# A change to a kernel

A Trainium2 kernel in Tile. Each change is traced through the code before it is run; then its result is given, and at the end why.

## The inputs

From the reference program:

~~~python
D_MODEL = 1024
BATCH = 1
SEQ = 512
DEPTH = 1
CHUNK = 64
D_MIX = D_MODEL
GROUP_W = D_MIX // 4
EPS = 1e-6
SB_HEADS = 4
SB_HEAD_DIM = GROUP_W // SB_HEADS
SB_BLOCK = 128
RG_WIDTH = GROUP_W
RG_BLOCKS = 4
RG_BLOCK_DIM = RG_WIDTH // RG_BLOCKS
RG_CONV = 4
RG_C = 8.0
HG_HEADS = 4
HG_DK = GROUP_W // HG_HEADS
HG_DV = GROUP_W // HG_HEADS
M2_HEADS = 4
M2_HEAD_DIM = GROUP_W // M2_HEADS
M2_GROUPS = 2
M2_STATE = 128
M2_CONV = 4
M2_CONV_DIM = GROUP_W + 2 * M2_GROUPS * M2_STATE
N_EXPERTS = 32
TOP_K = 4
D_FF = D_MODEL
SWIGLU_LIMIT = 7.0
SWIGLU_ALPHA = 1.702
MOE_BLOCK = 128
IN_WIDTHS = ([GROUP_W] * 3
             + [GROUP_W] * 2
             + [GROUP_W] * 4
             + [GROUP_W, M2_CONV_DIM, M2_HEADS])
D_IN = sum(IN_WIDTHS)
kernel_name = "hybrid_sb_rglru_hgrn2_ssd_moe"
_first_inputs = setup_inputs
_narrow_inputs = setup_inputs
~~~

The reference program's inputs, by name, type and shape:

~~~text
x: float32 [1, 512, 1024]
norm_mix_g: float32 [1, 1024]
w_in: float32 [1, 1024, 3332]
sb_norm_g: float32 [1, 256]
rg_conv_w: float32 [1, 4, 256]
rg_conv_b: float32 [1, 256]
rg_wa: float32 [1, 4, 64, 64]
rg_ba: float32 [1, 256]
rg_wx: float32 [1, 4, 64, 64]
rg_bx: float32 [1, 256]
rg_lambda: float32 [1, 256]
rg_norm_g: float32 [1, 256]
hg_lower_bounds: float32 [1, 256]
hg_norm_g: float32 [1, 256]
m2_conv_w: float32 [1, 4, 768]
m2_conv_b: float32 [1, 768]
m2_dt_bias: float32 [1, 4]
m2_a_log: float32 [1, 4]
m2_d: float32 [1, 4]
m2_norm_g: float32 [1, 256]
w_out: float32 [1, 1024, 1024]
norm_ffn_g: float32 [1, 1024]
router_w: float32 [1, 1024, 32]
router_b: float32 [1, 32]
moe_w_gu: float32 [1, 32, 1024, 2048]
moe_b_gu: float32 [1, 32, 2048]
moe_w_down: float32 [1, 32, 1024, 1024]
moe_b_down: float32 [1, 32, 1024]
final_norm_g: float32 [1024]
~~~

## The kernel

This version passes the check below. Parts that the changes do not touch are left out, as marked.

~~~python
import concourse.bass as bass
import concourse.tile as tile
from concourse import mybir
from concourse.bass import ds
from concourse.masks import make_identity
from concourse._compat import with_exitstack
from contextlib import ExitStack
from itertools import islice
import concourse._compat as _compat
def _quiet(msg, *args, **kwargs):
    pass
_compat.warn_once_per_call_stack = _quiet
# ... lines 13 to 17 left out
FR = mybir.dt.float32r
BF = mybir.dt.bfloat16
# ... lines 20 to 22 left out
OP = mybir.AluOpType
PSUM = bass.MemoryType.PSUM
T, D, KD, NT = 512, 1024, 8, 4
EPS = 1e-6
T4 = 17
PAR = [("sb_norm_g", 2), ("rg_conv_w", 8), ("rg_conv_b", 2), ("rg_ba", 2), ("rg_bx", 2),
       ("rg_lambda", 2), ("rg_norm_g", 2), ("hg_lower_bounds", 2), ("hg_norm_g", 2), ("m2_conv_w", 24),
       ("m2_conv_b", 6), ("m2_norm_g", 2), ("norm_ffn_g", 8)]
NE, NHV = 32, 14
LIMIT, ALPHA = 7.0, 1.702
# ... lines 33 to 39 stand in the diff
    nc.vector.tensor_copy(c["identb"], ident[0:64, 0:64])
    it = ra.tile([128, 192], I32, name="it_i")
    nc.gpsimd.iota(it, pattern=[[1, 192]], base=0, channel_multiplier=0)
    iota = c["iota"] = keep.tile([128, 192], F32, name="iota")
    nc.gpsimd.tensor_copy(iota, it)
    pi = keep.tile([128, 1], I32, name="pi_i")
    nc.gpsimd.iota(pi, pattern=[[0, 1]], base=0, channel_multiplier=1)
    pc = c["pc"] = keep.tile([128, 8], F32, name="pc")
# ... lines 48 to 50 left out
    p32 = keep.tile([128, 1], I32, name="p32")
# ... lines 52 to 63 left out
    of = c["onef"] = keep.tile([128, 128], F32, name="onef")
    nc.gpsimd.memset(of, 1.0)
    tris = ra.tile([128, 128], F32, name="tris")
    nc.gpsimd.affine_select(tris, of, pattern=[[1, 128]], compare_op=OP.is_gt, fill=0.0, base=0, channel_multiplier=-1)
    c["trib"] = keep.tile([128, 128], BF, name="trib")
    nc.gpsimd.tensor_copy(c["trib"], tris)
    c["tri3"] = keep.tile([32, 3, 32], F32, name="tri3")
    nc.gpsimd.tensor_copy(c["tri3"], tris[0:32, None, 0:32].to_broadcast([32, 3, 32]))
    c["rb"] = keep.tile([128, NE], F32, name="rb")
    nc.sync.dma_start(c["rb"], a["router_b"].to_broadcast([128, NE]))
    c["gB"] = ra.tile([128, D], F32, name="gB")
    nc.sync.dma_start(c["gB"], a["norm_ffn_g"].to_broadcast([128, D]))
# ... lines 76 to 94 stand in the diff
        g.tensor_copy(bgu[:, cols], b)
        g.tensor_tensor(b, b, bgu[:, cols], op=OP.subtract)
        g.tensor_copy(bgu[32:64, cols], b[32:64, :])
# ... lines 98 to 106 stand in the diff
    if q < 8:
        nc.sync.dma_start(w, a["moe_w_gu"][0, esl, 128 * q:128 * q + 128, :].rearrange("e p f -> p (e f)"))
    else:
        q -= 8
        src = a["moe_w_down"][0, esl, 256 * q:256 * q + 256, :].rearrange("e (p j) f -> p (e j) f", j=2)
        nc.sync.dma_start(w.rearrange("p (j f) -> p j f", j=2), src)
    return w
def moe_prefetch(nc, ring, a):
    return [moe_chunk(nc, ring, a, None, q) for q in range(RING)]
class Router:
    def __init__(r, tc, a, acc, mp, tb, ra, c, hg, s2p):
        r.s2p = s2p
        r.hg = hg
        r.tc, r.nc, r.a, r.acc, r.mp, r.tb, r.ra, r.c = tc, tc.nc, a, acc, mp, tb, ra, c
# ... lines 121 to 130 left out
        rt = tb
# ... lines 132 to 145 left out
    def bank(r):
        return r.mp.tile([128, 512], F32, name="m")
    def rstd_a(r, o, i_, scale):
        r.nc.scalar.activation(o, i_, AF.Ln, bias=r.eps, scale=scale)
        r.nc.scalar.activation(o, o, AF.Exp, scale=-0.5)
    def rstd_b(r, o, i_, scale, tmp):
        nc = r.nc
        nc.vector.tensor_scalar(i_, i_, scale, EPS, op0=OP.mult, op1=OP.add)
# ... lines 154 to 157 left out
    def tile(r, i):
        nc, c = r.nc, r.c
        h = r.acc[:, i, :]
        hT = r.ra.tile([128, KD, 128], F32, name="hT")
        hg = r.hg[:, 1024 * (i % 2):1024 * (i % 2) + 1024]
# ... lines 163 to 168 left out
                nc.tensor.transpose(p[:, 128 * k:128 * k + 128], h[:, 512 * b + 128 * k:512 * b + 128 * k + 128], c["ident"])
# ... lines 170 to 175 left out
        nc.scalar.activation(xh, h, AF.Square, accum_out=r.ssq[:, i:i + 1])
# ... lines 177 to 197 left out
        nc.scalar.activation(xh, hg, AF.Copy, scale=ri)
# ... lines 199 to 209 left out
    def tables(r):
        nc, c, rt = r.nc, r.c, r.tb
# ... lines 212 to 218 left out
        pt = r.bank()
        for i in range(NT):
            nc.tensor.transpose(pt[0:32, 128 * i:128 * i + 128], r.pm[:, i, :], c["ident"])
        sc = r.sc = rt.tile([96, 8], F32, name="sc")
# ... lines 223 to 228 left out
        PM = r.PM = rt.tile([96, NTB], F32, name="PM")
# ... lines 230 to 241 left out
    def more(r):
        nc, c, rt = r.nc, r.c, r.tb
        pc, iota, pk, PM, sc = c["pc"], c["iota"], r.pk, r.PM, r.sc
        cnt, kc, rank, cap, ov, nb, st, t0 = (sc[:, i:i + 1] for i in range(8))
# ... lines 246 to 258 left out
        nc.vector.tensor_scalar(t0, rank, 1.0, 32.0, op0=OP.is_equal, op1=OP.mult)
        nc.vector.scalar_tensor_tensor(cap, cap, 64.0, t0, op0=OP.add, op1=OP.add)
# ... lines 261 to 304 left out
        nc.vector.tensor_tensor(r.posP[:, :, 32:64], p[:, 0:128].rearrange("p (i r) -> p i r", r=32),
                                ob[:, None, :].to_broadcast([128, NT, 32]), op=OP.subtract)
        yield
    def bdown(r):
        nc = r.nc
        for i in range(NT):
            ps_ = [r.bank(), r.bank()]
            for dh in range(2):
                nc.tensor.matmul(ps_[dh], r.gmT[:, 128 * i:128 * i + 128], r.c["bd"][:, 512 * dh:512 * dh + 512],
                                 start=True, stop=True)
            for dh in range(2):
                o = r.acc[:, i, 512 * dh:512 * dh + 512]
# ... lines 317 to 323 stand in the diff
    def bank():
        return mp.tile([128, 512], F32, name="m")
    sp = ctx.enter_context(tc.tile_pool(name="sp", bufs=3))
    wk = rt.wk = ctx.enter_context(tc.tile_pool(name="wk", bufs=1))
    class Unit:
        def __init__(u, col, heavy, base=0):
            u.heavy, u.base, u.n, u.col = heavy, base, 128 if heavy else 32 if base else 64, col
            if col is not None:
                u.pos = posP[:, :, col:col + 1]
                u.gate = gatP[:, :, col:col + 1]
                u.sel = PMb[:, col:col + 1]
# ... lines 335 to 381 left out
    def bias(us):
# ... lines 383 to 389 left out
                    nc.tensor.matmul(u.h[q], bl, c["bgu"][:, 512 * q:512 * q + 512], start=True, stop=False)
# ... lines 391 to 400 left out
                    nc.tensor.matmul(u.h[q], bl, c["bgu"][:, 512 * q:512 * q + 512], start=True, stop=False)
    def gemm1(us, chunk, pre, k):
        W = chunk(k)
# ... lines 404 to 414 left out
    def act_a(u, x):
        if x == 0:
            u.av = wk.tile([128, 1024], F32, name="av")
# ... lines 418 to 439 left out
        for t_ in range(4):
# ... lines 441 to 453 left out
    def gemm2(us, chunk, pre, f):
        W = down_tile(chunk, f)
        for u in us:
# ... lines 457 to 461 left out
            elif u.base:
                if f == 1:
                    act_t(u, 0, None)
                if f % 2:
                    for j in range(2):
                        W = down_tile(chunk, f - 1 + j)
                        for dh in range(2):
                            o = 64 * j + 32 * dh
                            nc.tensor.matmul(u.y[0][o:o + 32, :], u.aT[:, j, f // 2, :], W[:, 512 * dh:512 * dh + 512],
                                             start=f == 1, stop=f == KD - 1)
            else:
                for dh in range(2):
                    nc.tensor.matmul(u.y[0][64 * dh:64 * dh + 64, :], u.aT[:, 2 * (f // 4) + f % 2, (f // 2) % 2, :],
# ... lines 475 to 481 stand in the diff
                dh, j = x % 2, x // 2 * 64
                parts.append((dh, slice(j + n * dh, j + n * dh + n), slice(j + n - n * dh, j + 2 * n - n * dh)))
            for dh, s_, o_ in parts:
                nc.scalar.activation(u.yS[s_, dh, :], u.y[0][s_, :], AF.Copy)
            for dh, s_, o_ in parts:
                nc.vector.tensor_tensor(u.yS[o_, dh, :], u.y[0][s_, :], u.yS[s_, dh, :].bitcast(F32), op=OP.subtract)
            return
        n = len(u.y)
        u.yH = wk.tile([128, n, 512], FR, name="yH")
        u.yL = wk.tile([128, n, 512], FR, name="yL")
# ... lines 492 to 494 left out
    def combine(u):
        p = bank()
        nc.tensor.matmul(p, u.idc.to_broadcast([NTB, 128]), posT, start=True, stop=True)
        S = s2p.tile([128, T], FR, tag="s2", name="S")
        sc = pc[:, 0:1] if u.heavy else pc[:, 2:3] if u.base else pc[:, 1:2]
        nc.vector.tensor_scalar(S, p, sc, None, op0=OP.is_equal)
# ... lines 501 to 522 left out
        for _ in range(n):
# ... lines 524 to 583 left out
    def loader(n):
        got = dict(enumerate(first)) if n == 0 else {}
        reg = None
        if n:
            col = seq[n][0].col
# ... lines 589 to 642 left out
    def final(after=None):
# ... lines 644 to 648 left out
        for j in range(0, NT, 2):
# ... lines 650 to 652 left out
                o = wk.tile([128, D], F32, tag="av", name="fsq")
                nc.scalar.activation(o, acc[:, i, :], AF.Square, accum_out=fs[:, i:i + 1])
            v, ri, t_ = (fs[:, 4 * x + j:4 * x + j + 2] for x in range(3))
            rt.rstd_a(ri, v, 1.0 / D)
            ws.append((j, v, ri, t_))
        for j, v, ri, t_ in ws:
# ... lines 659 to 694 left out
def tile_kernel(ctx, tc, a, out):
    nc = tc.nc
    idp = ctx.enter_context(tc.tile_pool(name="idp", bufs=1))
    mp = ctx.enter_context(tc.tile_pool(name="mp", bufs=4, space=PSUM))
# ... lines 699 to 701 left out
    const = br_es.enter_context(tc.tile_pool(name="const", bufs=1))
    ps_es = mix_es.enter_context(ExitStack())
    ps = ps_es.enter_context(tc.tile_pool(name="ps", bufs=4, space=PSUM))
    proj_es = mix_es.enter_context(ExitStack())
    pre = ExitStack()
    prep = pre.enter_context(tc.tile_pool(name="prep", bufs=1))
    uw = proj_es.enter_context(tc.tile_pool(name="uw", bufs=1, side="right"))
    wst = proj_es.enter_context(tc.tile_pool(name="wst", bufs=3, side="right"))
    ctx.enter_context(tc.manual_schedule())
    def pbank():
        return ps.tile([128, 512], F32, name="p")
    def mbank():
        return mp.tile([128, 512], F32, name="m")
# ... lines 715 to 723 stand in the diff
            c0 = blocks[len(loaded)]
            w = wst.tile([128, KD, 260], F32, name="wnat")
            nc.sync.dma_start(w[:, :, 0:256], a["w_in"][0, :, c0:c0 + 256].rearrange("(k p) c -> p k c", p=128))
            if c0 == 512:
                nc.sync.dma_start(w[:, :, 256:260], a["w_in"][0, :, 3328:3332].rearrange("(k p) c -> p k c", p=128))
            loaded.append(w)
    for _ in range(3):
        load_block()
    prow = const.tile([128, 128], F32, name="prow")
    pcol = {}
    npar = 0
    for name, n in PAR:
        src = a[name]
        if len(src.shape) == 3:
            src = src.rearrange("o k (r p) -> (o k r) p", p=128)
        else:
            src = src.rearrange("o (r p) -> (o r) p", p=128)
        nc.sync.dma_start(prow[npar:npar + n, :], src)
        pcol[name] = npar
# ... lines 743 to 746 left out
    dcol = const.tile([128, 2], F32, name="dcol")
    for ti in range(2):
        for hh in range(2):
            h = 2 * ti + hh
            nc.sync.dma_start(dcol[64 * hh:64 * hh + 64, ti:ti + 1], a["m2_d"][0:1, h:h + 1].to_broadcast([64, 1]))
    wab = const.tile([128, 4, 128], F32, name="wab")
    ident = idp.tile([128, 128], F32, name="ident")
# ... lines 754 to 756 left out
    tiny_t = const.tile([128, 1], F32, name="tiny_t")
    nc.gpsimd.memset(tiny_t, 2.0 ** -62)
    nc.gpsimd.memset(wab, 0.0)
    for ti in range(2):
        for hh in range(2):
# ... lines 762 to 774 left out
    for i in range(NT):
# ... lines 776 to 779 left out
        nc.scalar.activation(ri, ri, AF.Exp, scale=-0.5)
        xs.append(prep.tile([128, D], F32, name="xs", bufs=4))
# ... lines 782 to 844 left out
    def fill(n=1):
        for _ in range(n):
            next(filler, None)
    raw = {}
    def to_raw(name, sl, scale=None):
        def f(s):
            if name not in raw:
                raw[name] = t4(name)
            if scale is None:
                nc.scalar.activation(raw[name][:, sl, :], s.p, AF.Copy)
            else:
                nc.scalar.activation(raw[name][:, sl, :], s.p, AF.Copy, scale=scale)
        return f
# ... lines 858 to 868 left out
    def v_dt(s):
        if "va" not in raw:
            raw["va"] = t4("va")
        nc.scalar.activation(raw["va"].rearrange("p i (b c) -> p (i b) c", b=2)[:, s.tok, :], s.p[:, 0:256], AF.Copy)
        nc.vector.tensor_tensor(dtr[:, s.tok, :], s.p[:, 256:260], dtb[:, 0, :], op=OP.add)
    def v_i(s):
        if "vi" not in raw:
            raw["vi"] = t4("vi")
        nc.scalar.activation(raw["vi"].rearrange("p i (b c) -> p (i b) c", b=2)[:, s.tok, :], s.p[:, 0:256], AF.Copy)
    def add(block, *evacs):
        for j, e in enumerate(evacs):
            items.append(Item(block, j, e, j if len(evacs) == 4 else None))
# ... lines 881 to 888 stand in the diff
    add(8, to_raw("bg", 0), to_raw("bg", 1))
    add(9, to_raw("zg", 0), to_raw("zg", 1))
    for x in range(3):
        add(10 + x, *(conv_to(f"xc{x}", j, j, "m2_conv_w", 6, "m2_conv_b", 2 * x + j) for j in range(2)))
    for k in range(KD):
        if k == 1:
            pk.append(pbank())
# ... lines 896 to 898 left out
        nc.scalar.activation(uH[:, k, :], pk[k], AF.Copy, scale=g)
# ... lines 900 to 904 left out
    blk64 = const.tile([128, 128], F32, name="blk64")
# ... lines 906 to 911 left out
    restart = const.tile([128, T], F32, name="restart")
# ... lines 913 to 922 left out
        for lv in (0, 1, 2, 3, 4):
# ... lines 924 to 930 left out
    mixp = br_es.enter_context(tc.tile_pool(name="mixp", bufs=1))
    def t4(name):
        return mixp.tile([128, 2, T], F32, tag="t4", bufs=T4, name=name)
    def t2(name):
        return mixp.tile([128, T], F32, tag="t2", bufs=4, name=name)
# ... lines 936 to 942 left out
    par = const.tile([128, npar], F32, name="par")
    nc.vector.tensor_copy(par, pps[:, :npar])
    gcol = idp.tile([128, KD], F32, name="gcol")
    nc.vector.tensor_copy(gcol, par[:, pcol["norm_ffn_g"]:pcol["norm_ffn_g"] + KD])
    def col(name, j):
        return par[:, pcol[name] + j:pcol[name] + j + 1]
# ... lines 949 to 954 left out
    def a_z(u):
        i, hp, W = u["i"], u["hp"], u["W"]
        u["p"] = []
        for hh in range(2):
# ... lines 959 to 965 left out
        for hh in range(2):
# ... lines 967 to 969 left out
    def a_keep(u):
        W = u["W"]
# ... lines 972 to 976 left out
        nc.scalar.activation(ee, ee, AF.Ln, bias=1.0)
        nc.vector.tensor_scalar(u["cc"][:, :, :W], zz, 0.0, None, op0=OP.max)
    def a_scan(u):
        for hh in range(2):
# ... lines 981 to 992 left out
        for hh in range(2):
# ... lines 994 to 1002 left out
    def side(g, n=1):
        for _ in range(n):
            if next(g, "end") == "end":
                return
    mH = mixtp.tile([128, KD, T], FR, name="mH")
    mL = mixtp.tile([128, KD, T], FR, name="mL")
    def norm_out(os, mats, cnt, gname, k0, gates=None, bank=mbank):
        sqs = []
        for o in os:
            sqs.append(t2("sq"))
            nc.scalar.activation(sqs[-1], o, AF.Square)
        yield
        for j, o in enumerate(os):
            if not (mats == "all" and j):
                p = bank()
                if mats == "all":
                    for q, sq in enumerate(sqs):
                        nc.tensor.matmul(p, ones, sq, start=q == 0, stop=q == len(sqs) - 1)
                else:
                    nc.tensor.matmul(p, mats, sqs[j], start=True, stop=True)
                yield
                rr = t2("rr")
                nc.scalar.activation(rr, p, AF.Ln, bias=eps_t, scale=1.0 / cnt)
                nc.scalar.activation(rr, rr, AF.Exp, scale=-0.5)
            m = t2("mm")
            nc.vector.scalar_tensor_tensor(m, o, col(gname, j), rr, op0=OP.mult, op1=OP.mult)
            if gates is not None:
                nc.vector.tensor_tensor(m, m, gates[j], op=OP.mult)
# ... lines 1031 to 1036 stand in the diff
        u = A[n]
        if n < 7:
            a_z(A[n + 1])
        a_keep(u)
        fill(2)
        a_scan(u)
        if n < 7:
            a_evac(A[n + 1])
        a_exp(u)
# ... lines 1046 to 1056 stand in the diff
            for hh in range(2):
# ... lines 1058 to 1075 stand in the diff
        lx = par[:, c:c + 2]
        nc.vector.scalar_tensor_tensor(lam[:, 0, :], lx, -1.0, lx, op0=OP.mult, op1=OP.min)
        nc.scalar.activation(lam[:, 0, :], lam[:, 0, :], AF.Exp)
        w, dw, z0 = (mixp.tile([128, 2], F32, name=f"lw{i}") for i in range(3))
        l = lam[:, 1, :]
        nc.vector.tensor_scalar(w, lam[:, 0, :], 1.0, None, op0=OP.add)
        nc.scalar.activation(l, w, AF.Ln)
# ... lines 1083 to 1087 left out
        nc.vector.reciprocal(dw, dw)
        nc.vector.tensor_tensor(l, l, dw, op=OP.mult)
        nc.vector.tensor_tensor(l, l, lam[:, 0, :], op=OP.mult)
        nc.vector.tensor_scalar(w, lx, 0.0, -1.0, op0=OP.min, op1=OP.mult)
        nc.vector.tensor_tensor(l, l, w, op=OP.add)
        nc.vector.tensor_scalar(lam[:, 2, :], l, 8.0, None, op0=OP.mult)
# ... lines 1094 to 1165 stand in the diff
        nc.gpsimd.memset(tt_, 0.0)
    def c_dec(lv):
        ex = t2("ex").rearrange("p (i b) -> p i b", i=2)
        ey = t2("ey").rearrange("p (i b) -> p i b", i=2)
        if lv == 0:
            ev = lambda t_: t_.rearrange("p i (b two) -> p i b two", two=2)
            nc.scalar.activation(ex, ev(cf)[:, :, :, 1], AF.Exp)
            nc.scalar.activation(ey, ev(cf)[:, :, :, 1], AF.Exp, scale=-1.0)
        else:
            m = 1 << lv
            bl = lambda t_: t_.rearrange("p i (b j) -> p (i b) j", j=2 * m)
            dd = t4("dd")
            G_ = bl(cG)
            nc.vector.tensor_tensor(bl(dd), G_, G_[:, :, m - 1:m].to_broadcast([128, T // m, 2 * m]), op=OP.subtract)
            nc.scalar.activation(ex.rearrange("p i (b j) -> p (i b) j", j=m), bl(dd)[:, :, m:], AF.Exp)
            nc.scalar.activation(ey.rearrange("p i (b j) -> p (i b) j", j=m), bl(dd)[:, :, :m], AF.Exp, scale=-1.0)
        return ex, ey
    def c_qk(lv, ex, ey):
        if lv == 0:
            ev = lambda t_: t_.rearrange("p i (b two) -> p i b two", two=2)
            nc.gpsimd.tensor_copy(ev(Q)[:, :, :, 0], ev(cq)[:, :, :, 0])
            nc.gpsimd.tensor_copy(ev(K)[:, :, :, 0], ev(ck)[:, :, :, 0])
            nc.vector.tensor_tensor(ev(Q)[:, :, :, 1], ev(cq)[:, :, :, 1], ex, op=OP.mult)
            nc.vector.tensor_tensor(ev(K)[:, :, :, 1], ev(ck)[:, :, :, 1], ey, op=OP.mult)
        else:
            m = 1 << lv
            bl = lambda t_: t_.rearrange("p i (b j) -> p (i b) j", j=2 * m)
            nc.vector.tensor_tensor(bl(Q)[:, :, m:], bl(cq)[:, :, m:], ex.rearrange("p i (b j) -> p (i b) j", j=m), op=OP.mult)
            nc.vector.tensor_tensor(bl(K)[:, :, :m], bl(ck)[:, :, :m], ey.rearrange("p i (b j) -> p (i b) j", j=m), op=OP.mult)
    def c_mm(lv):
        out_ = []
        for cp in range(2):
            for hh in range(2):
                p = pbank()
                pv = p.rearrange("p (x t) -> p x t", t=128)
                b = 64 * hh
                for c2 in range(2):
                    for ti in range(2):
                        t0 = 128 * (2 * cp + c2)
                        nc.tensor.matmul(pv[:, 2 * c2 + ti, :], K[b:b + 64, ti, t0:t0 + 128], Q[b:b + 64, ti, t0:t0 + 128],
                                         start=True, stop=True)
                out_.append((sc[hh][:, cp], pv))
        return out_
    def c_post(lv, out_):
        for dst, pv in out_:
            if lv == 0:
                nc.vector.tensor_tensor(dst, pv, lvm[0][:, None, :].to_broadcast([128, 4, 128]), op=OP.mult)
            elif lv <= 4:
                nc.vector.copy_predicated(dst, lvm[lv][:, None, :].to_broadcast([128, 4, 128]), pv)
            elif lv == 5:
                nc.scalar.activation(dst[0:32, :, 32:64], pv[0:32, :, 32:64], AF.Copy)
                nc.scalar.activation(dst[64:96, :, 96:128], pv[64:96, :, 96:128], AF.Copy)
            else:
                nc.scalar.activation(dst[0:64, :, 64:128], pv[0:64, :, 64:128], AF.Copy)
# ... lines 1220 to 1222 left out
    def d_small():
# ... lines 1224 to 1226 left out
        nA = dtb[:, 2, :]
# ... lines 1228 to 1249 left out
        nc.vector.tensor_tensor(rem, tot, cs, op=OP.subtract)
        nc.vector.tensor_tensor(rem2[:, 0:12], rem[:, 0:12], tot[:, 4:16], op=OP.add)
        nc.vector.tensor_tensor(rem3[:, 0:8], rem2[:, 0:8], tot[:, 8:16], op=OP.add)
        yield
        p = mbank()
        nc.tensor.transpose(p[:16, 0:128], cs, ident)
# ... lines 1256 to 1297 stand in the diff
                             start=True, stop=True)
        yield
        for j in range(NT):
            nc.vector.tensor_scalar(LO(h, j, 0, 128), pr[:, 128 * j:128 * j + 128], cs[:, 4 * j + h:4 * j + h + 1], 0.0,
                                    op0=OP.subtract, op1=OP.min)
        for j in range(NT):
            for i in range(j + 1, NT):
                bias = (rem, rem2, rem3)[i - j - 1]
                nc.scalar.activation(LO(h, j, 128 * (i - j), 128), pr[:, 128 * i:128 * i + 128], AF.Exp,
                                     bias=bias[:, 4 * j + h:4 * j + h + 1])
        for j in range(NT):
            nc.scalar.activation(LO(h, j, 0, 128), LO(h, j, 0, 128), AF.Exp)
            nc.gpsimd.affine_select(LO(h, j, 0, 128), LO(h, j, 0, 128), pattern=[[1, 128]], compare_op=OP.is_ge,
                                    fill=0.0, base=0, channel_multiplier=-1)
        yield
# ... lines 1313 to 1375 stand in the diff
        w = won[n][:, 512 * c2:512 * c2 + 512]
        nc.scalar.activation(woH, w, AF.Copy)
        nc.vector.tensor_tensor(woL, w, woH.bitcast(F32), op=OP.subtract)
        return woH, woL
    def wo_mm(p, i, k, c2, woH, woL):
        for q, (mm, ww) in enumerate(((mH, woH), (mH, woL), (mL, woH))):
            nc.tensor.matmul(p, mm[:, k, 128 * i:128 * i + 128], ww, start=(k == 0 and q == 0), stop=(k == KD - 1 and q == 2))
    def wo_steps(ps_, i0):
        todo = [(k, c2) for k in range(KD) for c2 in range(2)]
        ws = [wo_half(*todo[0])]
        for n, (k, c2) in enumerate(todo):
            if n + 1 < len(todo):
                ws.append(wo_half(*todo[n + 1]))
            for i in range(2):
                wo_mm(ps_[i][c2], i0 + i, k, c2, *ws[n])
# ... lines 1391 to 1446 stand in the diff
    accp = ctx.enter_context(tc.tile_pool(name="accp", bufs=1, side="right"))
    tb = ctx.enter_context(tc.tile_pool(name="tb", bufs=1, side="right"))
    ra = mix_es.enter_context(tc.tile_pool(name="ra", bufs=1, side="right"))
    acc = accp.tile([128, NT, D], F32, name="acc")
# ... lines 1451 to 1460 stand in the diff
            nc.vector.tensor_tensor(o, o, p[c2], op=OP.add)
    hh_ = [hp.tile([128, 1024], F32, name="h") for _ in range(2)]
    pb = [[h_[:, 0:512], h_[:, 512:1024]] for h_ in hh_]
    th1 = wo_steps(pb, 2)
# ... lines 1465 to 1471 stand in the diff
        if n < 5:
            side(t0)
# ... lines 1474 to 1479 stand in the diff
    residual(pb[1], 3)
    side(t2_)
    side(t3_)
    for _ in range(3):
        side(t2_)
        side(t3_)
    side(t3_, 2)
    rt.tables()
# ... lines 1488 to 1494 stand in the diff
        "moe_b_down", "final_norm_g"]
def kernel(**inputs):
    import numpy as _np
    import concourse.bacc as _bacc
    from concourse.bass_utils import run_bass_kernel_spmd as _run
# ... lines 1500 to 1510 left out
~~~

## The check

Each version is built for the chip and then run in the instruction-level simulator with its race detector on. The run must end, and the outputs must be finite and agree with the reference within bounds. A version can fail by a data race, a semaphore race, a deadlock, NaN or inf, wrong values, a read of memory that it has not written, or a refusal by the build. The simulator fills memory that was never written with NaN and refuses most reads of bytes that still belong to an earlier tile. Tile gives a tile its slot at its first write; tiles of one tag take their slots in the order in which the code first writes them, while other ready work may be reordered; a deadlock over slots is found when the kernel is built.

## Change 1, to the kernel above

~~~diff
--- before.py
+++ after.py
@@ -33,7 +33,7 @@
 RING = 8
 NTB = 64
 BIG, LL = 7, (1, 15)
-def moe_consts(tc, a, keep, ra, ident, gcol):
+def moe_consts(tc, a, keep, ra, ident, gcol, bgu, bd):
     nc = tc.nc
     c = {"ident": ident}
     c["identb"] = keep.tile([64, 64], BF, name="identb")
@@ -76,19 +76,20 @@
     c["rw"] = ra.tile([128, KD, NE], F32, name="rw")
     nc.sync.dma_start(c["rw"], a["router_w"][0].rearrange("(k p) e -> p k e", p=128))
     nc.gpsimd.tensor_tensor(c["rw"], c["rw"], gcol[:, :, None].to_broadcast([128, KD, NE]), op=OP.mult)
-    c["bgu"] = keep.tile([96, 2048], BF, name="bgu")
-    c["bd"] = keep.tile([96, D], FR, tag="yS", name="bd")
+    c["bgu"], c["bd"] = bgu, bd
     return c
-def moe_biases(tc, a, ra, c, hg):
+def moe_biases(tc, a, bp, st):
     nc = tc.nc
-    bgu, bd = c["bgu"], c["bd"]
-    bst = [hg[0:96, 0:1024], hg[0:96, 1024:2048], ra.tile([128, D], F32, tag="hT", name="bst")[0:96, :]]
-    for f in range(3):
+    g = nc.gpsimd
+    bgu = bp.tile([96, 2048], BF, name="bgu")
+    bd = bp.tile([96, D], FR, tag="yS", name="bd")
+    bst = [st[0:96, 0:1024], st[0:96, 1024:2048]]
+    def load(f):
+        src = a["moe_b_down"][0] if f == 2 else a["moe_b_gu"][0, :, 1024 * f:1024 * f + 1024]
         for s in range(3):
-            src = a["moe_b_down"][0] if f == 2 else a["moe_b_gu"][0, :, 1024 * f:1024 * f + 1024]
-            nc.sync.dma_start(bst[f][32 * s:32 * s + 32, :], src)
-    yield
-    g = nc.gpsimd
+            g.dma_start(bst[f % 2][32 * s:32 * s + 32, :], src)
+    load(0)
+    load(1)
     for f in range(2):
         cols = slice(1024 * f, 1024 * f + 1024)
         b = bst[f]
@@ -98,9 +99,11 @@
         g.tensor_copy(bgu[64:96, cols], b[64:96, :])
         g.tensor_tensor(b[64:96, :], b[64:96, :], bgu[64:96, cols], op=OP.subtract)
         g.tensor_copy(bgu[64:96, cols], b[64:96, :])
-        yield
-    g.tensor_copy(bd, bst[2])
-    g.tensor_tensor(bd[64:96, :], bst[2][64:96, :], bd[64:96, :].bitcast(F32), op=OP.subtract)
+        if f == 0:
+            load(2)
+    g.tensor_copy(bd, bst[0])
+    g.tensor_tensor(bd[64:96, :], bst[0][64:96, :], bd[64:96, :].bitcast(F32), op=OP.subtract)
+    return bgu, bd
 def moe_chunk(nc, ring, a, reg, q):
     w = ring.tile([128, 2048], F32, name="wch")
     esl = slice(0, 1) if reg is None else ds(reg, 1)
@@ -317,7 +320,7 @@
                 nc.vector.tensor_tensor(o, o, ps_[dh], op=OP.add)
             yield
 @with_exitstack
-def moe(ctx, tc, a, out, acc, c, ring, first, rt, mp, hp, s2p):
+def moe(ctx, tc, a, out, acc, c, ring, first, rt, mp, hp, s2p, bp):
     nc = tc.nc
     ident, iota, pc = c["ident"], c["iota"], c["pc"]
     xnH, xnL, posP, gatP, posT, PMb = rt.xnH, rt.xnL, rt.posP, rt.gatP, rt.posT, rt.PMb
@@ -475,7 +478,7 @@
                                      W[:, 512 * dh:512 * dh + 512], start=f == 0, stop=f == KD - 1)
     def yout(u):
         if not u.heavy:
-            u.yS = wk.tile([128, 2, 512], FR, name="yS", tag="av") if u.base else rt.tb.tile([128, 2, 512], FR, name="yS")
+            u.yS = wk.tile([128, 2, 512], FR, name="yS", tag="av") if u.base else bp.tile([128, 2, 512], FR, name="yS")
             n = u.n
             parts = []
             for x in range(64 // n * 2):
@@ -715,9 +718,9 @@
     xin = prep.tile([128, NT, D], F32, name="xin")
     for i in range(NT):
         nc.sync.dma_start(xin[:, i, :], a["x"][0, 128 * i:128 * (i + 1), :])
-    prow0 = const.tile([KD, 128], F32, name="prow0")
+    prow0 = prep.tile([KD, 128], F32, name="prow0")
     nc.sync.dma_start(prow0, a["norm_mix_g"].rearrange("o (r p) -> (o r) p", p=128))
-    blocks = [0, 256, 512, 1280, 1536, 1792, 2048, 768, 1024, 2304, 2560, 2816, 3072]
+    blocks = [0, 256, 512, 1536, 1280, 1792, 2048, 768, 1024, 2304, 2560, 2816, 3072]
     loaded = []
     def load_block():
         if len(loaded) < len(blocks):
@@ -881,8 +884,8 @@
     add(0, to_raw("qT", 0, 0.125), to_raw("qT", 1, 0.125))
     add(1, to_raw("kT", 0), to_raw("kT", 1))
     add(2, v_dt, v_dt, v_dt, v_dt)
-    add(3, to_raw("cq", 0), to_raw("cq", 1))
-    add(4, to_raw("cf", 0), to_raw("cf", 1))
+    add(3, to_raw("cf", 0), to_raw("cf", 1))
+    add(4, to_raw("cq", 0), to_raw("cq", 1))
     add(5, v_i, v_i, v_i, v_i)
     add(6, to_raw("cg", 0), to_raw("cg", 1))
     add(7, *(conv_to("bx", j, j, "rg_conv_w", 2, "rg_conv_b", j) for j in range(2)))
@@ -1031,6 +1034,15 @@
             nc.scalar.activation(mH[:, k0 + j, :], m, AF.Copy)
             nc.vector.tensor_tensor(mL[:, k0 + j, :], m, mH[:, k0 + j, :].bitcast(F32), op=OP.subtract)
             yield
+    lb = const.tile([128, 2, 2], F32, name="lb")
+    c0 = pcol["hg_lower_bounds"]
+    lbx = par[:, c0:c0 + 2]
+    nc.vector.tensor_tensor(lb[:, 0, :], lbx, lbx, op=OP.subtract)
+    nc.scalar.activation(lb[:, 0, :], lb[:, 0, :], AF.Exp)
+    nc.vector.reciprocal(lb[:, 1, :], lb[:, 0, :])
+    nc.vector.tensor_tensor(lb[:, 0, :], lb[:, 0, :], lb[:, 1, :], op=OP.mult)
+    nc.vector.tensor_tensor(lb[:, 0, :], lb[:, 0, :], lb[:, 0, :], op=OP.subtract)
+    nc.vector.tensor_scalar(lb[:, 1, :], lb[:, 0, :], -1.0, 1.0, op0=OP.mult, op1=OP.add)
     a_z(A[0])
     a_evac(A[0])
     for n in range(8):
@@ -1046,11 +1058,23 @@
         fill(1)
         if n:
             a_tr(A[n - 1])
+    cf, cq = raw["cf"], raw["cq"]
+    nc.scalar.activation(cf, cf, AF.Sigmoid)
+    sg = t4("sg")
+    nc.scalar.activation(sg, cq, AF.Sigmoid)
     fill(1)
     a_tr(A[7])
+    for j in range(2):
+        nc.vector.tensor_scalar(cf[:, j, :], cf[:, j, :], lb[:, 1, j:j + 1], lb[:, 0, j:j + 1], op0=OP.mult, op1=OP.add)
+    ck, cG = t4("ck"), t4("cG")
+    nc.gpsimd.tensor_scalar(ck, cf, -1.0, 1.0, op0=OP.mult, op1=OP.add)
+    nc.vector.tensor_tensor(cq, cq, sg, op=OP.mult)
+    fill(1)
+    for j in range(2):
+        nc.scalar.activation(cf[:, j, :], cf[:, j, :], AF.Ln, bias=tiny_t)
+        nc.vector.tensor_tensor_scan(cG[:, j, :], restart, cf[:, j, :], 0.0, op0=OP.mult, op1=OP.add)
     va = raw["va"].rearrange("p i (b c) -> p (i b) c", b=2)
-    fill(1)
-    oA = []
+    oA = t4("oA")
     for hp in range(2):
         p = pbank()
         for j in range(NT):
@@ -1058,18 +1082,8 @@
                 h = 2 * hp + hh
                 nc.tensor.matmul(p[64 * hh:64 * hh + 64, 128 * j:], va[:, j, 64 * h:64 * h + 64],
                                  ablk(h, j, 0, T - 128 * j), start=j == 0, stop=j == NT - 1)
-        oA.append(p)
-    nA = norm_out(oA, "all", 256, "sb_norm_g", 0)
-    side(nA)
-    lb = const.tile([128, 2, 2], F32, name="lb")
-    c0 = pcol["hg_lower_bounds"]
-    lbx = par[:, c0:c0 + 2]
-    nc.vector.tensor_tensor(lb[:, 0, :], lbx, lbx, op=OP.subtract)
-    nc.scalar.activation(lb[:, 0, :], lb[:, 0, :], AF.Exp)
-    nc.vector.reciprocal(lb[:, 1, :], lb[:, 0, :])
-    nc.vector.tensor_tensor(lb[:, 0, :], lb[:, 0, :], lb[:, 1, :], op=OP.mult)
-    nc.vector.tensor_tensor(lb[:, 0, :], lb[:, 0, :], lb[:, 0, :], op=OP.subtract)
-    nc.vector.tensor_scalar(lb[:, 1, :], lb[:, 0, :], -1.0, 1.0, op0=OP.mult, op1=OP.add)
+        nc.scalar.activation(oA[:, hp, :], p, AF.Copy)
+    nA = norm_out([oA[:, 0, :], oA[:, 1, :]], "all", 256, "sb_norm_g", 0)
     def rg_const():
         lam = raw["lam"] = mixp.tile([128, 3, 2], F32, name="lam")
         c = pcol["rg_lambda"]
@@ -1094,72 +1108,44 @@
         nc.vector.tensor_scalar(lam[:, 1, :], lam[:, 2, :], -1.0, None, op0=OP.mult)
         yield
     rc = rg_const()
-    side(rc)
-    fill(1)
-    side(nA)
-    bx, bg = raw["bx"], raw["bg"]
-    t1 = t4("t1")
-    nc.scalar.activation(t1, bg, AF.Square)
-    nc.vector.tensor_scalar(t1, t1, 0.044715, 1.0, op0=OP.mult, op1=OP.add)
-    nc.vector.tensor_tensor(t1, t1, bg, op=OP.mult)
-    side(rc)
-    fill(1)
-    side(nA, 2)
-    lam = raw["lam"]
-    cq, cf, cg = raw["cq"], raw["cf"], raw["cg"]
+    cg = raw["cg"]
     vi = raw["vi"].rearrange("p i (b c) -> p (i b) c", b=2)
-    nc.scalar.activation(cf, cf, AF.Sigmoid)
-    brr, big, bth = t4("brr"), t4("big"), t4("bth")
-    pr = []
-    for j in range(2):
-        for x in range(2):
-            pr.append(pbank())
-            nc.tensor.matmul(pr[-1], wab[:, 2 * x + j, :], bx[:, j, :], start=True, stop=True)
-    fill(1)
-    for j in range(2):
-        nc.vector.tensor_scalar(cf[:, j, :], cf[:, j, :], lb[:, 1, j:j + 1], lb[:, 0, j:j + 1], op0=OP.mult, op1=OP.add)
-    ck, cG = t4("ck"), t4("cG")
-    nc.gpsimd.tensor_scalar(ck, cf, -1.0, 1.0, op0=OP.mult, op1=OP.add)
-    sg = t4("sg")
-    nc.scalar.activation(sg, cq, AF.Sigmoid)
-    nc.vector.tensor_tensor(cq, cq, sg, op=OP.mult)
-    for j in range(2):
-        nc.scalar.activation(brr[:, j, :], pr[2 * j], AF.Sigmoid, bias=col("rg_ba", j))
-        nc.scalar.activation(big[:, j, :], pr[2 * j + 1], AF.Sigmoid, bias=col("rg_bx", j))
-    fill(1)
-    for j in range(2):
-        nc.scalar.activation(bth[:, j, :], brr[:, j, :], AF.Tanh, scale=lam[:, 2, j:j + 1])
-    sg = t4("sg")
-    nc.scalar.activation(sg, cg, AF.Sigmoid)
-    nc.scalar.activation(t1, t1, AF.Sigmoid, scale=1.5957691216057308)
-    nc.gpsimd.tensor_tensor(cg, cg, sg, op=OP.mult)
-    nc.vector.tensor_tensor(big, big, bx, op=OP.mult)
-    nc.vector.tensor_tensor(bg, bg, t1, op=OP.mult)
-    fill(1)
-    def b_rest():
+    def b_all():
+        bx, bg, lam = raw["bx"], raw["bg"], raw["lam"]
+        t1 = t4("t1")
+        nc.scalar.activation(t1, bg, AF.Square)
+        nc.vector.tensor_scalar(t1, t1, 0.044715, 1.0, op0=OP.mult, op1=OP.add)
+        nc.vector.tensor_tensor(t1, t1, bg, op=OP.mult)
+        yield
+        brr, big, bth = t4("brr"), t4("big"), t4("bth")
+        for j in range(2):
+            for x, (o, bn) in enumerate(((brr, "rg_ba"), (big, "rg_bx"))):
+                p = mbank()
+                nc.tensor.matmul(p, wab[:, 2 * x + j, :], bx[:, j, :], start=True, stop=True)
+                nc.scalar.activation(o[:, j, :], p, AF.Sigmoid, bias=col(bn, j))
+        yield
+        for j in range(2):
+            nc.scalar.activation(bth[:, j, :], brr[:, j, :], AF.Tanh, scale=lam[:, 2, j:j + 1])
+        nc.scalar.activation(t1, t1, AF.Sigmoid, scale=1.5957691216057308)
+        nc.vector.tensor_tensor(big, big, bx, op=OP.mult)
+        nc.vector.tensor_tensor(bg, bg, t1, op=OP.mult)
+        yield
         for j in range(2):
             nc.scalar.activation(brr[:, j, :], brr[:, j, :], AF.Exp, scale=lam[:, 1, j:j + 1])
         mu = t4("mu")
         nc.vector.tensor_tensor(mu, brr, brr, op=OP.mult)
-        yield
         nc.vector.scalar_tensor_tensor(bth, mu, 1.0, bth, op0=OP.add, op1=OP.mult)
+        yield
         nc.scalar.activation(bth, bth, AF.Sqrt)
         yield
         nc.vector.memset(bth[:, :, 0:1], 1.0)
         nc.vector.tensor_tensor(big, big, bth, op=OP.mult)
-        yield
         for j in range(2):
             nc.vector.tensor_tensor_scan(bth[:, j, :], brr[:, j, :], big[:, j, :], 0.0, op0=OP.mult, op1=OP.add)
         yield
         nc.vector.tensor_tensor(bth, bth, bg, op=OP.mult)
-        yield from norm_out([bth[:, 0, :], bth[:, 1, :]], "all", 256, "rg_norm_g", 2)
-    sB = b_rest()
-    for j in range(2):
-        nc.scalar.activation(cf[:, j, :], cf[:, j, :], AF.Ln, bias=tiny_t)
-        nc.vector.tensor_tensor_scan(cG[:, j, :], restart, cf[:, j, :], 0.0, op0=OP.mult, op1=OP.add)
-    side(sB)
-    fill(1)
-    side(sB)
+        raw["hs"] = bth
+        yield
     sc = [t4(f"sc{hh}").rearrange("p a (x t) -> p a x t", t=128) for hh in range(2)]
     Q, K = t4("qb"), t4("kb")
     for tt_ in (Q, K):
@@ -1256,42 +1242,9 @@
         yield
         nc.vector.tensor_copy(csT, p[:16, 0:128])
         yield
-    sD = d_small()
-    exy = c_dec(0)
-    c_qk(0, *exy)
-    exy = c_dec(1)
-    fill(1)
-    eG = qh = None
-    gl = mixp.tile([128, 2, NT], F32, name="gl")
-    b4 = lambda t_: t_.rearrange("p i (c j) -> p (i c) j", j=128)
-    for lv in range(7):
-        o_ = c_mm(lv)
-        if lv < 6:
-            c_qk(lv + 1, *exy)
-        fill(1)
-        c_post(lv, o_)
-        if lv < 5:
-            exy = c_dec(lv + 2)
-        side(sB)
-        side(sD)
-        if lv == 4:
-            eG = t4("eG")
-            nc.scalar.activation(eG, cG, AF.Exp)
-            dl_ = t4("dd")
-            nc.vector.tensor_tensor(b4(dl_), b4(cG)[:, :, 127:128].to_broadcast([128, 8, 128]), b4(cG), op=OP.subtract)
-            nc.scalar.activation(dl_, dl_, AF.Exp)
-        if lv == 5:
-            nc.vector.tensor_copy(gl, eG.rearrange("p i (c j) -> p i c j", j=128)[:, :, :, 127])
-            nc.vector.tensor_tensor(dl_, dl_, ck, op=OP.mult)
-            nc.vector.tensor_tensor(eG, eG, cq, op=OP.mult)
-            qh = eG
-        fill(1 if lv % 2 else 0)
-    st = mixp.tile([128, 2, 64], F32, name="st")
     LT = []
     LO = lambda h, j, lo, n: LT[4][:, 256 * h + lo:256 * h + lo + n] if j == 2 else LT[h][:, AO[j] + lo:AO[j] + lo + n]
     def d_decay(h):
-        if not LT:
-            LT.extend(t4(f"LT{x}").rearrange("p a b -> p (a b)") for x in range(5))
         pr = mbank()
         for i in range(NT):
             nc.tensor.matmul(pr[:, 128 * i:128 * i + 128], ident[0:16, 4 * i + h:4 * i + h + 1].to_broadcast([16, 128]), csT,
@@ -1313,63 +1266,57 @@
     def decays():
         for h in range(4):
             yield from d_decay(h)
-    side(sB, 100)
-    side(sD, 100)
     sL = decays()
-    oC = [pbank(), pbank()]
-    for c in range(NT):
-        t0 = 128 * c
-        if c < NT - 1:
-            pt = pbank()
-            for ti in range(2):
-                nc.tensor.transpose(pt[:, 128 * ti:128 * ti + 128], dl_[:, ti, t0:t0 + 128], ident)
-            kn = t2("kn")[:, 0:256]
-            nc.scalar.activation(kn, pt[:, 0:256], AF.Copy)
-        for ti in range(2):
-            for hh in range(2):
-                h = 2 * ti + hh
-                o = oC[ti][64 * hh:64 * hh + 64, t0:t0 + 128]
-                nc.tensor.matmul(o, vi[:, c, 64 * h:64 * h + 64], sc[hh][:, c // 2, 2 * (c % 2) + ti, :],
-                                 start=True, stop=c == 0)
-            if c:
-                for hh in range(2):
-                    b = 64 * hh
-                    o = oC[ti][b:b + 64, t0:t0 + 128]
-                    nc.tensor.matmul(o, st[b:b + 64, ti, :], qh[b:b + 64, ti, t0:t0 + 128], start=False, stop=True)
-        side(sL)
+    sD = d_small()
+    exy = c_dec(0)
+    c_qk(0, *exy)
+    exy = c_dec(1)
+    side(nA)
+    fill(1)
+    gl = mixp.tile([128, 2, NT], F32, name="gl")
+    b4 = lambda t_: t_.rearrange("p i (c j) -> p (i c) j", j=128)
+    for lv in range(7):
+        o_ = c_mm(lv)
+        if lv < 6:
+            c_qk(lv + 1, *exy)
+        fill(2)
+        c_post(lv, o_)
+        if lv < 5:
+            exy = c_dec(lv + 2)
+        side(nA)
+        side(sD, 2)
+        side(rc)
+        if lv == 3:
+            fill(100)
+            proj_es.close()
+            ring = ctx.enter_context(tc.tile_pool(name="ring", bufs=RING, side="right"))
+            s2p = ctx.enter_context(tc.tile_pool(name="s2p", bufs=6, side="right"))
+            won = []
+            for k in range(0, KD, 2):
+                w = ring.tile([128, 2048], F32, name="wch")
+                nc.sync.dma_start(w.rearrange("p (j f) -> p j f", j=2),
+                                  a["w_out"][0, 128 * k:128 * k + 256, :].rearrange("(j p) f -> p j f", p=128))
+                won += [w[:, 0:1024], w[:, 1024:2048]]
+            for _ in range(3):
+                w = ring.tile([128, 2048], F32, name="wch")
+                LT.extend((w[:, 0:1024], w[:, 1024:2048]))
+            hg = ring.tile([128, 2048], F32, name="wch")
+            bp = ctx.enter_context(tc.tile_pool(name="bp", bufs=1, side="right"))
+            bgu, bd = moe_biases(tc, a, bp, hg)
+        if lv == 4:
+            eG = t4("eG")
+            nc.scalar.activation(eG, cG, AF.Exp)
+            dl_ = t4("dd")
+            nc.vector.tensor_tensor(b4(dl_), b4(cG)[:, :, 127:128].to_broadcast([128, 8, 128]), b4(cG), op=OP.subtract)
+            nc.scalar.activation(dl_, dl_, AF.Exp)
+            side(sL, 4)
+        if lv == 5:
+            nc.vector.tensor_copy(gl, eG.rearrange("p i (c j) -> p i c j", j=128)[:, :, :, 127])
+            nc.vector.tensor_tensor(dl_, dl_, ck, op=OP.mult)
+            nc.vector.tensor_tensor(eG, eG, cq, op=OP.mult)
+            qh = eG
+            side(sL, 4)
         fill(1)
-        if c < NT - 1:
-            pu = pbank()
-            for ti in range(2):
-                for hh in range(2):
-                    h = 2 * ti + hh
-                    nc.tensor.matmul(pu[64 * hh:64 * hh + 64, 64 * ti:64 * ti + 64], kn[:, 64 * h:64 * h + 64],
-                                     vi[:, c, 64 * h:64 * h + 64], start=True, stop=True)
-            for ti in range(2):
-                if c == 0:
-                    nc.vector.tensor_copy(st[:, ti, :], pu[:, 64 * ti:64 * ti + 64])
-                else:
-                    nc.vector.scalar_tensor_tensor(st[:, ti, :], st[:, ti, :], gl[:, ti, c:c + 1],
-                                                   pu[:, 64 * ti:64 * ti + 64], op0=OP.mult, op1=OP.add)
-        side(sL)
-    nC = norm_out(oC, blk64, 64, "hg_norm_g", 4, gates=[cg[:, 0, :], cg[:, 1, :]])
-    side(nC)
-    fill(1)
-    side(nC)
-    fill(100)
-    side(nC, 100)
-    side(sL, 100)
-    proj_es.close()
-    ring = ctx.enter_context(tc.tile_pool(name="ring", bufs=RING, side="right"))
-    s2p = ctx.enter_context(tc.tile_pool(name="s2p", bufs=6, side="right"))
-    first, won = [], []
-    for k in range(0, KD, 2):
-        w = ring.tile([128, 2048], F32, name="wch")
-        nc.sync.dma_start(w.rearrange("p (j f) -> p j f", j=2),
-                          a["w_out"][0, 128 * k:128 * k + 256, :].rearrange("(j p) f -> p j f", p=128))
-        won += [w[:, 0:1024], w[:, 1024:2048]]
-    while len(first) < RING - 4:
-        first.append(moe_chunk(nc, ring, a, None, len(first)))
     def wo_half(n, c2):
         woH = s2p.tile([128, 512], FR, tag="s2", name="woH")
         woL = s2p.tile([128, 512], FR, tag="s2", name="woL")
@@ -1391,56 +1338,110 @@
             yield
     zg, xcs = raw["zg"], [raw[f"xc{x}"] for x in range(3)]
     xc = [xcs[i // 2][:, i % 2, :] for i in range(6)]
+    sB = b_all()
     for x in (1, 2, 0):
         sg = t4("sg")
         nc.scalar.activation(sg, xcs[x], AF.Sigmoid)
         nc.vector.tensor_tensor(xcs[x], xcs[x], sg, op=OP.mult)
-    sg = t4("sg")
-    nc.scalar.activation(sg, zg, AF.Sigmoid)
-    nc.gpsimd.tensor_tensor(zg, zg, sg, op=OP.mult)
-    pa = [[mbank() for _ in range(2)] for _ in range(2)]
-    th0 = wo_steps(pa, 0)
+    for g_ in (zg, cg):
+        sg = t4("sg")
+        nc.scalar.activation(sg, g_, AF.Sigmoid)
+        nc.gpsimd.tensor_tensor(g_, g_, sg, op=OP.mult)
+    side(sB)
+    st = mixp.tile([128, 2, 64], F32, name="st")
     xd = t4("xd").rearrange("p a (b h c) -> p (a b) h c", b=2, c=64)
     oD = []
     def d_score(g, j):
         n = T - 128 * j
-        p = pbank()
+        p = mbank()
         nc.tensor.matmul(p[:, :n], xc[2 + g][:, 128 * j:128 * j + 128], xc[4 + g][:, 128 * j:], start=True, stop=True)
         return p
-    pscore = d_score(0, 0)
-    for i2 in range(2):
-        p = pbank()
-        for i in range(2):
+    def d_loop():
+        pscore = d_score(0, 0)
+        for i2 in range(2):
+            p = mbank()
+            for i in range(2):
+                for ti in range(2):
+                    nc.tensor.transpose(p[:, 256 * i + 128 * ti:256 * i + 128 * ti + 128],
+                                        xc[ti][:, 128 * (2 * i2 + i):128 * (2 * i2 + i) + 128], ident)
+            nc.vector.tensor_tensor(xd[:, 2 * i2:2 * i2 + 2].rearrange("p i h c -> p (i h) c"),
+                                    p.rearrange("p (x c) -> p x c", c=64),
+                                    dt[:, 8 * i2:8 * i2 + 8][:, :, None].to_broadcast([128, 8, 64]), op=OP.mult)
+        gj = [(g, j) for g in range(2) for j in range(NT)]
+        for x, (g, j) in enumerate(gj):
+            n = T - 128 * j
+            if j == 0:
+                po = mbank()
+            for hh in range(2):
+                l_ = LO(2 * g + hh, j, 0, n)
+                nc.vector.tensor_tensor(l_, l_, pscore[:, :n], op=OP.mult)
+            if x + 1 < len(gj):
+                pscore = d_score(*gj[x + 1])
+            yield
+            for hh in range(2):
+                h = 2 * g + hh
+                nc.tensor.matmul(po[64 * hh:64 * hh + 64, 128 * j:], xd[:, j, h, :], LO(h, j, 0, n), start=j == 0, stop=j == NT - 1)
+            if j == NT - 1:
+                if g == 0:
+                    raw["y"] = t4("y")
+                y = raw["y"][:, g, :]
+                nc.vector.scalar_tensor_tensor(y, xc[g], dcol[:, g:g + 1], po, op0=OP.mult, op1=OP.add)
+                nc.vector.tensor_tensor(y, y, zg[:, g, :], op=OP.mult)
+                oD.append(y)
+        yield
+    dD = d_loop()
+    oC = [pbank(), pbank()]
+    for c in range(NT):
+        t0 = 128 * c
+        if c < NT - 1:
+            pt = pbank()
             for ti in range(2):
-                nc.tensor.transpose(p[:, 256 * i + 128 * ti:256 * i + 128 * ti + 128],
-                                    xc[ti][:, 128 * (2 * i2 + i):128 * (2 * i2 + i) + 128], ident)
-        nc.vector.tensor_tensor(xd[:, 2 * i2:2 * i2 + 2].rearrange("p i h c -> p (i h) c"),
-                                p.rearrange("p (x c) -> p x c", c=64),
-                                dt[:, 8 * i2:8 * i2 + 8][:, :, None].to_broadcast([128, 8, 64]), op=OP.mult)
-    gj = [(g, j) for g in range(2) for j in range(NT)]
-    for x, (g, j) in enumerate(gj):
-        n = T - 128 * j
-        if j == 0:
-            po = pbank()
-        for hh in range(2):
-            l_ = LO(2 * g + hh, j, 0, n)
-            nc.vector.tensor_tensor(l_, l_, pscore[:, :n], op=OP.mult)
-        if x + 1 < len(gj):
-            pscore = d_score(*gj[x + 1])
-        side(th0)
-        for hh in range(2):
-            h = 2 * g + hh
-            nc.tensor.matmul(po[64 * hh:64 * hh + 64, 128 * j:], xd[:, j, h, :], LO(h, j, 0, n), start=j == 0, stop=j == NT - 1)
-        if j == NT - 1:
-            y = t2("y")
-            nc.vector.scalar_tensor_tensor(y, xc[g], dcol[:, g:g + 1], po, op0=OP.mult, op1=OP.add)
-            nc.vector.tensor_tensor(y, y, zg[:, g, :], op=OP.mult)
-            oD.append(y)
+                nc.tensor.transpose(pt[:, 128 * ti:128 * ti + 128], dl_[:, ti, t0:t0 + 128], ident)
+            kn = t2("kn")[:, 0:256]
+            nc.scalar.activation(kn, pt[:, 0:256], AF.Copy)
+        for ti in range(2):
+            for hh in range(2):
+                h = 2 * ti + hh
+                o = oC[ti][64 * hh:64 * hh + 64, t0:t0 + 128]
+                nc.tensor.matmul(o, vi[:, c, 64 * h:64 * h + 64], sc[hh][:, c // 2, 2 * (c % 2) + ti, :],
+                                 start=True, stop=c == 0)
+            if c:
+                for hh in range(2):
+                    b = 64 * hh
+                    o = oC[ti][b:b + 64, t0:t0 + 128]
+                    nc.tensor.matmul(o, st[b:b + 64, ti, :], qh[b:b + 64, ti, t0:t0 + 128], start=False, stop=True)
+        side(sB)
+        side(dD)
+        if c < NT - 1:
+            pu = pbank()
+            for ti in range(2):
+                for hh in range(2):
+                    h = 2 * ti + hh
+                    nc.tensor.matmul(pu[64 * hh:64 * hh + 64, 64 * ti:64 * ti + 64], kn[:, 64 * h:64 * h + 64],
+                                     vi[:, c, 64 * h:64 * h + 64], start=True, stop=True)
+            for ti in range(2):
+                if c == 0:
+                    nc.vector.tensor_copy(st[:, ti, :], pu[:, 64 * ti:64 * ti + 64])
+                else:
+                    nc.vector.scalar_tensor_tensor(st[:, ti, :], st[:, ti, :], gl[:, ti, c:c + 1],
+                                                   pu[:, 64 * ti:64 * ti + 64], op0=OP.mult, op1=OP.add)
+        side(dD)
+    side(sB)
+    side(dD, 100)
+    side(sB, 100)
+    hs = raw["hs"]
+    pa = [[mbank() for _ in range(2)] for _ in range(2)]
+    th0 = wo_steps(pa, 0)
+    nB = norm_out([hs[:, 0, :], hs[:, 1, :]], "all", 256, "rg_norm_g", 2, bank=pbank)
+    nC = norm_out(oC, blk64, 64, "hg_norm_g", 4, gates=[cg[:, 0, :], cg[:, 1, :]], bank=pbank)
     nD = norm_out(oD, ones, 128, "m2_norm_g", 6, bank=pbank)
-    for _ in range(4):
-        side(nD)
-        side(th0)
-    side(nD, 100)
+    first = []
+    for _ in range(3):
+        first.append(moe_chunk(nc, ring, a, None, len(first)))
+    for g in (nB, nC, nD):
+        for _ in range(5):
+            side(g)
+            side(th0)
     ps_es.close()
     br_es.close()
     hp = ctx.enter_context(tc.tile_pool(name="hp", bufs=2, space=PSUM))
@@ -1451,10 +1452,8 @@
     for i in range(NT):
         nc.sync.dma_start(acc[:, i, :], a["x"][0, 128 * i:128 * (i + 1), :])
     side(th0, 100)
-    hg = ra.tile([128, 2048], F32, name="hg")
-    mc = moe_consts(tc, a, tb, ra, ident, gcol)
+    mc = moe_consts(tc, a, tb, ra, ident, gcol, bgu, bd)
     rt = Router(tc, a, acc, mp, tb, ra, mc, hg, s2p)
-    bs = moe_biases(tc, a, ra, mc, hg)
     def residual(p, i):
         for c2 in range(2):
             o = acc[:, i, 512 * c2:512 * c2 + 512]
@@ -1465,7 +1464,6 @@
     side(th1, 2)
     residual(pa[0], 0)
     residual(pa[1], 1)
-    side(bs, 100)
     t0, t1 = rt.tile(0), rt.tile(1)
     for n in range(6):
         side(th1, 2)
@@ -1474,6 +1472,8 @@
         if n > 0:
             side(t1)
     side(th1, 100)
+    while len(first) < RING - 1:
+        first.append(moe_chunk(nc, ring, a, None, len(first)))
     t2_, t3_ = rt.tile(2), rt.tile(3)
     residual(pb[0], 2)
     side(t2_)
@@ -1488,7 +1488,7 @@
     while len(first) < RING:
         first.append(moe_chunk(nc, ring, a, None, len(first)))
     mix_es.close()
-    moe(tc, a, out, acc, mc, ring, first, rt, mp, hp, s2p)
+    moe(tc, a, out, acc, mc, ring, first, rt, mp, hp, s2p, bp)
 _INS = ["x", "norm_mix_g", "w_in", "sb_norm_g", "rg_conv_w", "rg_conv_b", "rg_wa", "rg_ba", "rg_wx", "rg_bx",
         "rg_lambda", "rg_norm_g", "hg_lower_bounds", "hg_norm_g", "m2_conv_w", "m2_conv_b", "m2_dt_bias", "m2_a_log",
         "m2_d", "m2_norm_g", "w_out", "norm_ffn_g", "router_w", "router_b", "moe_w_gu", "moe_b_gu", "moe_w_down",
~~~

### Trace

1. Hunks in order.
- `moe_consts` receives `bgu, bd` instead of allocating them in `keep`.
- `moe_biases` allocates both in `bp`, stages through two halves of `st`, and issues its DMAs from gpsimd.
- `moe` and `yout` take tag `yS` from `bp`.
- `prow0` moves from `const` to `prep`. Blocks 3 and 4 swap (1536, 1280), and so do the `add` lines.
- `lb`, the cf/cq sigmoids, `ck` and `cG` move up. `oA` becomes a t4 tile.
- `b_all` replaces `b_rest` and uses `mbank`.
- At lv 3 the projection pools close and `ring`, `s2p`, `bp` open. `LT` and `hg` become ring tiles.
- The oC loop moves after the sigmoids, and `d_loop` becomes a generator on `mbank`.
- nB, nC, nD interleave with th0. `first` gets 3 chunks, then fills to 7, then 8.

2. Block swap. `IN_WIDTHS` puts the hgrn columns q, f, i, g at 1280, 1536, 1792, 2048. Index 3 is now 1536 with `to_raw("cf"...)`, and index 4 is 1280 with `to_raw("cq"...)`. The `c0 == 512` block stays at index 2. Names and columns agree.

3. Are `raw["cf"]`, `raw["cq"]`, `raw["vi"]`, `raw["cg"]` present when read? The A loop issues fill(2)+fill(1), so 24 nexts, and `cg` is looked up after 26. The passing code read both halves of `bg` (item indices 20 and 21) after 27 nexts. `cg` starts at index 16, at least four items earlier; cf and cq are indices 8 to 11. The filler body is left out, but that ordering leaves room.

4. `lb` reads `par`, copied from `pps` long before, and `restart` and `tiny_t` are written in the earlier setup. cf passes through sigmoid, affine, `ck`, then Ln, in the old order on each tile. `c_dec(0)` reads Ln(cf) afterwards. Nothing reads cf stale.

5. Tag t4, 17 slots. At lv 0 to 2 the worst case has cq, vi, cg, bx, bg, zg, ck, cG, xc0, xc1, oA, two sc, Q and K live: 15, plus one `dd`, which makes 16. When does oA go? `norm_out` with "all" reads it last on its fourth resume. The sides are one before the loop, then lv 0, 1, 2, so it ends at lv 2. At lv 4 the other 14 and xc2, plus eG and dl_, make 17, the `dd` of c_dec(6) being finished. Exactly full, not over. Temporaries inside the left-out conv and attention code cannot be counted.

6. Later t4. After lv 6: vi, cg, bx, bg, zg, xc0-2, sc×2, eG, dl_ = 12. The `sg` tiles come and go. The first `side(sB)` adds t1 (13). At c=0 brr and big follow (15), then xd (16). At c=1 bth comes (17), then bx and t1 end (15). At c=2 `mu` comes and goes, and the fifth side of dD writes `y` (16). It fits, and every release lies earlier in program order.

7. Tag t2, 4 slots. Before the loop exy holds 2 and nA's two sq make 4. At lv 0 `c_qk(1, *exy)` frees two before `c_dec(2)` takes two, and then the matmuls consume sq. At lv 1 ex, ey, rr, mm make 4. At lv 2 ex, ey, rr plus mm make 4. No cycle.

8. Does csT exist when `decays` starts? `side(sD, 2)` runs at lv 0 to 4, so ten resumes precede `side(sL, 4)`. Three yields of d_small are printed; any in lines 1224 to 1249 are unseen. Each decay has two yields, four decays make eight, and `side(sL, 4)` at lv 4 and lv 5 covers all eight. Every exp and select is emitted before d_loop.

9. `LT` layout. Six halves of 1024 columns exist and indices 0 to 4 are used. Head h holds j=0 (512), j=1 (384) and j=3 (128), total 1024. Index 4 holds 4×256. LT[5] is never read.

10. Ring, 8 slots. won takes 4, LT 3, hg 1. The three early `moe_chunk` calls follow `side(dD, 100)`, so the last LT reads are already issued; the pool hands out free slots, and exactly three come free. won is still needed by th1. The next four chunks stand after `side(th1, 100)`, when won is finished. The eighth stands before `mix_es.close()`, behind the router work that uses hg. No chunk needs a slot whose last reader comes later on its path.

11. `moe_biases`. `load(0)` and `load(1)` fill partitions 0-95 of each half. f=0 rewrites bst[0]; `load(2)` then overwrites it, a write after read that Tile orders. bd is built from bst[0] and finished before f's later users. All operands are SBUF, so GpSimd may touch them, and the DMAs need no cast. hg is then reused by the Router as the same tile.

12. Do th0's reads of mH/mL come after their writes? `wo_steps` yields once per (k, c2). During nB, th0 makes steps 1-5: k=0, 0, 1, 1, 2. nB writes k=2 on its third resume and k=3 on its fourth. During nC, steps 6-10 are k=2, 3, 3, 4, 4; nC writes k=4 on resume 3 and k=5 on resume 5. During nD, steps 11-15 are k=5, 5, 6, 6, 7; nD writes k=6 on resume 3, before step 13, and k=7 on resume 5, before step 15. The tightest, steps 13 and 15, still follow their writes.

13. PSUM. `pa` takes all four mp banks only after dD and sB are drained, and nB, nC, nD use `bank=pbank`. ps holds oC (2) plus one norm bank. In d_loop pscore, its successor and `po` can coexist, and b_all frees each bank with its activation. The `po` group keeps one start per 64-partition half, and the Trainium skill states that groups in different quadrants of one bank are independent. No bank is shared by two live tiles.

14. `raw["lam"]`: `rc` gets seven sides before b_all; the passing code needed two. `raw["hs"]` is set before the final drains end. All b_all yields (seven) are consumed.

15. Space. At lv 3 the right side holds 64 KiB ring, 12 KiB s2p and 8 KiB bp. The passing version held 76 KiB there beside the same left pools, so growth is 8 KiB less the `prow0` trim. Later tb loses the same 8 KiB and ra loses hg. The left total contains unseen tiles and cannot be formed.

16. Weighing. No certain fault emerged. What remains is the uncountable space growth at lv 3, the exactly full t4 tag, and d_small's unseen yields, in that order of risk. The riskiest new access is the th0 step 15 read of mH[:, 7], closed by `for _ in range(5): side(g); side(th0)`, in which nD writes k=7 on its fifth resume just before. The forecast is that the version passes.

Verdict before the run: it passes the check (chance of passing: 75 in 100).

### Result

The version passed the check.

## Why change 1 passed

A near version deadlocked:

~~~text
DeadlockException: Deadlock detected!
Tile mm_2363 (needed by I-2364, InstTensorScalarPtr from kernel.py::1031) is waiting for a slot of tag 't2' of pool 'mixp' (bufs=4); all of that tag's slots are held by rr_2360, sq_2336, y_2128, y_2174.
If the tiles on a line above must be live at the same time, raise bufs= for their tag or give some of them another tag.
  line 1505, in kernel: with tile.TileContext(nc) as tc:
~~~

From that version to this one:

~~~diff
--- before.py
+++ after.py
@@ -1285,5 +1285,5 @@
             exy = c_dec(lv + 2)
         side(nA)
-        side(sD)
+        side(sD, 2)
         side(rc)
         if lv == 3:
@@ -1383,5 +1383,7 @@
                 nc.tensor.matmul(po[64 * hh:64 * hh + 64, 128 * j:], xd[:, j, h, :], LO(h, j, 0, n), start=j == 0, stop=j == NT - 1)
             if j == NT - 1:
-                y = t2("y")
+                if g == 0:
+                    raw["y"] = t4("y")
+                y = raw["y"][:, g, :]
                 nc.vector.scalar_tensor_tensor(y, xc[g], dcol[:, g:g + 1], po, op0=OP.mult, op1=OP.add)
                 nc.vector.tensor_tensor(y, y, zg[:, g, :], op=OP.mult)
~~~

The deciding place is tag `t2`, four slots, in the closing `for g in (nB, nC, nD)` loop. While both `y` tiles stood in `t2`, nD's third resume needed a fifth slot: `y`, `y`, the second `sq` and `rr` held four and `mm` waited, the five tiles the message names. Counting ids from `y_2174` places `mm_2363` in nD (likely; the message gives no generator).

The second `sq` goes free only after its matmul on nD's fourth resume. Between those resumes th0's thirteenth step multiplies `mm[:, k, ...]` with k=6, which nD's waiting `m` must first produce. On TensorE, whose instructions `tc.manual_schedule()` keeps in the order written, that matmul stands ahead of the one that would free `sq`: a cycle.

Here `raw["y"] = t4("y")` takes both halves out of `t2`, so at that point only the second `sq`, `rr` and `mm` hold slots. The t4 slot is there: 14 live when `y` is written (`dl_` has its last read in the transposes at the top of c=2), `y` making 15 of 17.

The passing kernel also had `y = t2("y")`. There th0 had made eight steps before nD, so the four interleaved ones read k=4, 4, 5, 5, none made by nD, and the second `sq` could be freed. The deciding rules are the code's slot count and that queue order.

On a chip. No chip run of this version is shown, and a pass in the simulator leaves that open.

The trace in hindsight. The forecast was right. One count is false: step 6 still holds `dl_` when `y` is written, though the c=2 transposes, its last readers, stand before that side of dD, so `y` makes 15 and not 16; the error is on the safe side. Step 6 comes nearest to the deciding line: its "writes `y` (16)" shows that t4 has room for the moved tile. Step 12 lists the order that mattered, k=6 at step 13 after nD's third resume, but only as write before read. Step 7 counts `t2` through lv 2 and stops, so the demand in nD, where the near version locked, was never counted; step 16 ranks other risks and names the k=7 read. Steps 3, 5, 8 and 15 leaned on left-out lines (filler, conv temporaries, d_small's yields, left pools); the pass settles those doubts for this build and simulator.

To carry over. When a change interleaves a producer generator with a matmul generator that reads its results, recount each slot tag at every resume, and check whether the TensorE instruction that frees a slot is queued behind a matmul waiting for that same producer.
